# A change to a kernel

A Trainium2 kernel in raw Bass. Each change is traced through the code before it is run; then its result is given, and at the end why.

## The inputs

From the reference program:

~~~python
D_MODEL = 1024
BATCH = 1
SEQ = 256
DEPTH = 2
HEAD_DIM = 64
SWA_Q_HEADS = 8
SWA_KV_HEADS = 2
SWA_G = SWA_Q_HEADS // SWA_KV_HEADS
DSA_Q_HEADS = 8
DSA_KV_HEADS = 1
DSA_G = DSA_Q_HEADS // DSA_KV_HEADS
IDX_HEADS = 8
IDX_DIM = 32
TOPK_MAX = 256
WINDOW = 128
BLOCK = 128
ROPE_THETA = 10000.0
PLE_DIM = 256
MIX_WIDTH = (SWA_Q_HEADS + DSA_Q_HEADS) * HEAD_DIM
D_FF = -(-(8 * D_MODEL) // (3 * 256)) * 256
DN_ALPHA = (2 * DEPTH) ** 0.25
DN_BETA = (8 * DEPTH) ** -0.25
LN_EPS = 1e-5
NEG = -1e30
IN_SIZES = (SWA_Q_HEADS * HEAD_DIM, SWA_KV_HEADS * HEAD_DIM, SWA_KV_HEADS * HEAD_DIM,
            DSA_Q_HEADS * HEAD_DIM, DSA_KV_HEADS * HEAD_DIM, DSA_KV_HEADS * HEAD_DIM,
            IDX_HEADS * IDX_DIM, IDX_DIM, IDX_HEADS)
IN_COLS = sum(IN_SIZES)
MEM_LEN = 256
MLA_HEADS = 8
MLA_NOPE = 64
MLA_ROPE = 32
MLA_V = 64
MLA_Q_RANK = 384
MLA_KV_RANK = 256
ROPE_BASE = 10000.0
NSA_HEADS = 8
NSA_KV_HEADS = 2
NSA_GROUP = NSA_HEADS // NSA_KV_HEADS
NSA_DH = 64
def setup_inputs(seed=0):
    out = dict(first_inputs(seed))
    for name, value in second_inputs(seed + 1).items():
        if name != "x":
            out[name + "_2"] = value
    return out
def setup_inputs(seed=0):
    import zlib
    import numpy as np
    out = dict(_drawn_inputs(seed))
    spreads = {}
    factors = {'attn_sinks': 8.0,
     'idx_k_g': 7.342,
     'idx_k_b': 8.0,
     'ln_in_g_2': 2.711,
     'ln_mem_g_2': 8.0,
     'ln_mem_b_2': 5.586,
     'mla_cq_g_2': 8.0,
     'mla_ckv_g_2': 8.0,
     'nsa_pe_k_2': 8.0,
     'nsa_w1_k_2': 3.11,
     'nsa_b1_k_2': 8.0,
     'nsa_w2_k_2': 3.294,
     'nsa_pe_v_2': 8.0,
     'nsa_b1_v_2': 8.0,
     'ffn_conv_b_2': 6.466}
    for name, (base, spread) in spreads.items():
        noise = np.random.default_rng([zlib.crc32(name.encode()), seed]).standard_normal(out[name].shape)
        drawn = base * np.exp(spread * noise) if base else spread * noise
        out[name] = __import__('jax').numpy.asarray(drawn.astype(out[name].dtype))
    for name, factor in factors.items():
        out[name] = (out[name] * factor).astype(out[name].dtype)
    return out
~~~

## The kernel

This version passes the check below. Parts that the changes do not touch are left out, as marked.

~~~python
from contextlib import ExitStack
import math
import numpy as np
import concourse.bass as bass
from concourse import mybir
F32 = mybir.dt.float32
F32R = mybir.dt.float32r
I32 = mybir.dt.int32
ALU = mybir.AluOpType
ACT = mybir.ActivationFunctionType
AX = mybir.AxisListType
P = 128
S = 256
NT = S // P
D = 1024
KD = D // P
L = 2
TC = 256
FF = 2816
FS = FF // TC
H = 8
DH = 64
# ... lines 23 to 25 left out
MASKED = -1e31
NEG = -1e30
TAKEN = -3e38
TOPK = min(256, S // 4)
LOWEST = -3.4e38
QA, KA, VA, QB, KB, VB, QI, KI, WI, IN1 = 0, 512, 640, 768, 1280, 1344, 1408, 1664, 1696, 1704
IN1_GROUPS = ((KB, IN1), (QB, KB), (QA, 512), (512, QB))
CQ, CKV, KR, NQ, KC, KSL, VSL, KWN, VWN, GL, IN2 = 0, 384, 640, 672, 1184, 1440, 1568, 1696, 1824, 1952, 1976
IN2_GROUPS = ((0, 512), (512, 1024), (1024, 1536), (1536, IN2))
QR, KVR = 384, 256
XR = 2 * NT
# ... lines 37 to 43 stand in the diff
HI_STEPS = {1: (7, 8, 9), 2: (10, 11, 13)}
LO_STEPS = {1: (8, 9, 10), 2: (12, 13, 14)}
XQ_HALF = (20, 30)
# ... lines 47 to 49 left out
NL = 5
NW = 3
SWA, DSA, SLC, WIN, MLA = "swa", "dsa", "slc", "win", "mla"
def constants():
# ... lines 54 to 56 left out
    causal = np.where(diag, MASKED, 0.0)
# ... lines 58 to 108 left out
        tiles.append(((2, "kv", lm, k), rows(w["xa_wkv_2"][lm])[:, :, k * TC:(k + 1) * TC]))
# ... lines 110 to 117 left out
        by_groups(1, "pg", l, rows(w["w_pg"][l]), halves)
# ... lines 119 to 157 left out
    both = [(q, t) for q in range(head, n - tail) for t in range(NT)]
# ... lines 159 to 167 left out
    for _, _, _, t in units:
        for _ in range(2):
# ... lines 170 to 177 left out
def build(nc, w, c, out):
    tiles, ti, geo = plan_tiles(w)
# ... lines 180 to 211 left out
    def memory_slot(block, l, step):
        if step not in slots[block]:
            return None
        return FIRST_HALF[block, l] + slots[block].index(step)
# ... lines 216 to 220 left out
    with ExitStack() as ctx:
        def sb(name, shape, dt=F32):
            return ctx.enter_context(nc.sbuf_tensor(name, [P] + shape, dt))
        def sem(name):
            return ctx.enter_context(nc.semaphore(name))
        with nc.sbuf_tensor("raw", [P, NL, 2048], F32) as raw:
# ... lines 227 to 230 left out
        with nc.sbuf_tensor("sy", [P, 2, 2048], F32) as sy:
# ... lines 232 to 236 left out
        r1 = sb("r1", [4096])
        r2 = sb("r2", [4608])
        with nc.sbuf_tensor("r3r", [P, 4096], F32R) as r3r:
# ... lines 240 to 244 left out
        with nc.sbuf_tensor("cblocks", [P, 2560], F32) as cblocks:
# ... lines 246 to 248 left out
        causal = sb("causal", [S])
# ... lines 250 to 253 left out
        cos64 = sb("cos64", [NT, 64])
        sin64 = sb("sin64", [NT, 64])
# ... lines 256 to 266 left out
        wi_s = sb("wi_s", [NT, H])
        top8 = sb("top8", [8])
# ... lines 269 to 273 left out
        memT = sb("memT", [KD, S])
# ... lines 275 to 293 left out
        psw = ctx.enter_context(nc.psum_tensor("psw", [P, 4, 512], F32))
        psa = ctx.enter_context(nc.psum_tensor("psa", [P, 4, 512], F32))
# ... lines 296 to 301 left out
        tile_done = sem("tile_done")
# ... lines 303 to 329 left out
        proj_ready = sem("proj_ready")
        ki_var = sem("ki_var")
# ... lines 332 to 343 stand in the diff
        mix_hi = sem("mix_hi")
        mix_ready = sem("mix_ready")
# ... lines 346 to 387 left out
        kv_part = sem("kv_part")
        kv_staged = sem("kv_staged")
# ... lines 390 to 406 left out
        iscore = r3[:, 13 * S:13 * S + NT * S].rearrange("p (t k) -> p t k", t=NT)
        dmask = r2[:, NT * 13 * P:NT * 13 * P + NT * S].rearrange("p (t k) -> p t k", t=NT)
        memory = xraw[:].rearrange("p (t d) -> p t d", t=NT)
        gb2 = r3[:, 0:2 * D].rearrange("p (i d) -> p i d", i=2)
        soft = sy[:].rearrange("p b (h k) -> p b h k", h=H)
# ... lines 412 to 418 stand in the diff
        between_stage = pt[:, 3, :].rearrange("p (b c) -> p b c", b=2)
        stage = [r1[:, 3584:4096].rearrange("p (b c) -> p b c", b=2), gb[:, 1, 512:1024].rearrange("p (b c) -> p b c", b=2)]
# ... lines 421 to 454 left out
        def place(buf, i):
# ... lines 456 to 461 left out
        def tile_view(buf, i):
            return tile_flat(buf, i).rearrange("p (k c) -> p k c", k=tiles[i][1].shape[1])
        def loaded(i):
            if i in extra:
                return extra_loaded, 16 * (extra_use[i] + 1)
            return tile_loaded[seq[i] % NL], 16 * (seq[i] // NL + 1)
        def bank2(ps, b):
            return ps[:, b, :].rearrange("p (t c) -> p t c", t=2)
# ... lines 470 to 475 left out
        def bci(ap, n):
            return ap.unsqueeze(2).broadcast_to([P, ap.shape[1], n])
        norms = {}
        def add_norm(key, g, b, place=gb):
# ... lines 480 to 543 left out
        for l in range(L):
# ... lines 545 to 547 left out
            for i, kv in enumerate("kv"):
                add_param(0, b1_row(l, i), w[f"nsa_b1_{kv}_2"][l])
                add_param(0, pe_row(l, i), w[f"nsa_pe_{kv}_2"][l].rearrange("c d -> (c d)"))
# ... lines 551 to 557 stand in the diff
        def _(sp):
            for j, vec in enumerate((w["ln_in_g"], w["ln_in_b"])):
                sp.dma_start(gb_row[:, j, :], vec.rearrange("(o d) -> o d", o=1)).then_inc(gb_loaded, 16)
            sp.dma_start(xtok[:, 0, :], w["x"][0, 0:P, :]).then_inc(x_loaded[0], 16)
            sp.dma_start(ident[:], c["ident"]).then_inc(ident_loaded, 16)
            def load_gb(key):
# ... lines 564 to 566 left out
                elif x["n"]:
                    sp.wait_ge(x_ready, XR * max(z["n"] + 1 for z in norms.values() if z["place"] is gb and z["n"] < x["n"]))
                sp.dma_start(x["place"][:, 0, :], x["g"].partition_broadcast(P)).then_inc(gb_loaded, 16)
                sp.dma_start(x["place"][:, 1, :], x["b"].partition_broadcast(P)).then_inc(gb_loaded, 16)
# ... lines 571 to 605 left out
                sp.dma_start(tile_view("raw", i), tiles[i][1]).then_inc(loaded(i)[0], 16)
# ... lines 607 to 620 left out
        def _(pe):
# ... lines 622 to 637 left out
            def token_stage(block, name, l, n, ready, head, tail, free=lambda g, t: None, before={}):
                for q, t in passes(n, head, tail):
                    if (q, t) in before:
                        before[(q, t)]()
                    key = (block, name, l, q)
                    g, k0, whole = geo[key]
                    wh, wl = take(key)
                    kt, cols = wh.shape[1], wh.shape[2]
                    if k0 == 0:
                        free(g, t)
                    tok = slice(t * P, (t + 1) * P)
                    for kk in range(kt):
                        k = k0 + kk
                        turns_ready(ready, t, k)
                        ins = product(token_bank(g, t)[:, 0:cols], xhi[:, k, tok], xlo[:, k, tok], wh[:, kk, :],
                                      wl[:, kk, :], k == 0, k == KD - 1)
                    if t == 1:
                        ins.then_inc(tile_done, 1)
                    elif whole:
                        ins.then_inc(part_done, 1)
# ... lines 658 to 677 left out
            def by_features_wide(key, bank0, free, ready=None):
                wh, wl = take(key)
                for ch in range(TC // P):
                    bank = psw[:, bank0 + ch, :]
# ... lines 682 to 693 left out
            def by_features_by_token(keys, ready, read, turns):
# ... lines 695 to 706 left out
                for i, key in enumerate(keys):
# ... lines 708 to 716 left out
                    ins.then_inc(tile_done, 1)
            def norm_turns(key, t, src=xtok, staged=None):
                for b in range(2):
                    if staged is not None:
                        pe.wait_ge(kv_staged, staged + b + 1)
                    pe.wait_ge(x_ready, XR * norms[key]["n"] + 2 * t + b + 1)
                    for kk in range(4):
                        k = 4 * b + kk
                        ins = pe.transpose(turned_bank(t, b)[:, kk, :], src[:, t, k * P:(k + 1) * P], ident[:])
                    ins.then_inc(mem_turned if key[1] == "mem" else act_turned, 1)
# ... lines 727 to 733 left out
            def memory_half(n, out=psa[:, 3, 0:TC]):
                key, half = (2, "kv", n // 16, n // 2 % 8), n % 2
                pe.wait_ge(*loaded(ti[key]))
                weight, piece = tile_view("raw", ti[key]), slice(half * P, (half + 1) * P)
                for k in range(KD):
                    if key[3] < 4:
                        ins = pe.matmul(out, weight[:, k, piece], memT[:, k, :], start=k == 0, stop=k == KD - 1)
# ... lines 741 to 746 stand in the diff
            def attention(block, l, qT, kT, v, first_values=lambda t: None, filler=lambda step: None):
                first = 2 * unit0(block, l)
                count = 2 * sum(1 for x in units if x[0] == block and x[1] == l)
                for i in range(first, first + count + 3):
                    if i < first + count:
                        u, hf = divmod(i, 2)
                        kind, t = units[u][2:]
                        nk = (t + 1) * P
                        if i >= 2:
                            pe.wait_ge(smax_done, i - 1)
                        for b in range(2):
                            for a in range(2):
                                h = a * 4 + hf * 2 + b
                                ins = pe.matmul(psw[:, 2 * (i % 2) + a, b * S:b * S + nk],
                                                qT(kind, h, t), kT(kind, h, nk), start=True, stop=True)
# ... lines 762 to 772 stand in the diff
                        n = i - 3
                        u, hf = divmod(n, 2)
# ... lines 775 to 808 left out
            def ffn(block, l, f0, norm_key, behind_up=lambda: None, first_free=lambda bank: None, turns=None):
# ... lines 810 to 820 left out
                for s in range(FS):
# ... lines 822 to 840 left out
                    for j in down_steps(s):
# ... lines 842 to 844 left out
                        ins.then_inc(tile_done, 1)
                for t in range(NT):
                    for half in range(2):
                        ins = down(FS - 2, t, half)
                    if t == 1:
                        ins.then_inc(tile_done, 1)
                    for half in range(2):
                        ins = down(FS - 1, t, half)
                        ins.then_inc(tile_done if t == 1 and half == 1 else part_done, 1)
# ... lines 854 to 863 left out
            for l in range(L):
                x_in = (1, "in", 0) if l == 0 else (1, "2", l - 1)
                pe.wait_ge(p_ready, l + 1)
                pe.wait_ge(*loaded(ti[(1, "pp", l, 0)]))
                weight = tile_view("raw", ti[(1, "pp", l, 0)])
                for t in range(NT):
                    if t and l:
                        norm_turns(x_in, 0)
                    for half in range(2):
                        for kk in range(2):
                            tok = slice(t * P, (t + 1) * P)
                            col = slice(half * 512, (half + 1) * 512)
                            ins = pe.matmul(psw[:, 2 * t + half, :], pT[l][:, kk, tok], weight[:, kk, col],
# ... lines 877 to 885 stand in the diff
                    nk = (t + 1) * P
                    for h in range(H):
                        pr = slice(32 * (h % 4), 32 * (h % 4) + 32)
                        ins = pe.matmul(psa[:, h % 4, (h // 4) * S:(h // 4) * S + nk],
                                        headT[pr, 10 + h // 4, t * P:(t + 1) * P], headT[pr, 12, 0:nk],
                                        start=True, stop=True)
                    ins.then_inc(iscores_done, 1)
# ... lines 893 to 905 left out
                def first_heads():
                    if l == 0:
                        pe.wait_ge(mem_ready, KD)
                    pe.wait_ge(qki_roped, NT * (l + 1))
                    head_turns(0)
                    head_turns(1)
# ... lines 912 to 917 stand in the diff
                    else:
                        pe.wait_ge(proj_ready, 8 * l + 2 * (g - 2) + t + 1)
# ... lines 920 to 950 stand in the diff
                def gate_read(bank):
                    pe.wait_ge(pg_exp, 4 * l + (1, 3, 2, 4)[bank])
# ... lines 953 to 956 left out
            for l in range(L):
# ... lines 958 to 961 left out
                def second_turns():
# ... lines 963 to 965 left out
                    if l == 0:
                        pe.wait_ge(kv_staged, BORDER_HALF + 2)
# ... lines 968 to 986 left out
                for q in range(5):
# ... lines 988 to 993 left out
                    for kk in range(2):
                        for t in range(NT):
                            if q < 2:
                                src = nqp[:, t, (2 * q + kk) * P:(2 * q + kk + 1) * P]
                            elif q == 2:
                                c0 = (KSL, KWN)[kk]
                                src = proj2[:, t, c0:c0 + P]
                            else:
                                src = kdup[:, t, 2 * (q - 3) + kk, :, :].rearrange("p e d -> p (e d)")
# ... lines 1003 to 1028 left out
                    w1 = tile_view("raw", ti[key])
# ... lines 1030 to 1149 left out
        def _(act):
# ... lines 1151 to 1164 left out
            def turned_hi(key, t, hi=xhi):
                for b in range(2):
                    act.wait_ge(act_turned, 4 * turn[key] + 2 * t + b + 1)
                    nc.scalar.activation(hi[:, 4 * b:4 * b + 4, t * P:(t + 1) * P], turned_bank(t, b),
                                         ACT.Copy).then_inc(act_hi, 1)
            def mixed_hi(key):
                for b in range(4):
                    act.wait_ge(act_turned, 4 * turn[key] + b + 1)
                    nc.scalar.activation(xhi[:, 2 * b:2 * b + 2, :], bank2(psa, b), ACT.Copy).then_inc(act_hi, 1)
            def evict(block, name, l, n, head, copy, before={}, behind={}):
                for q, t in passes(n, head, 0):
                    key = (block, name, l, q)
                    g, _, whole = geo[key]
                    if (q, t) in before:
                        before[(q, t)]()
                    if whole:
                        if t == 0:
                            act.wait_ge(part_done, part[(block, name, l, g)])
                        else:
                            act.wait_ge(tile_done, ti[key] + 1)
# ... lines 1185 to 1201 left out
            def ffn_low(block, l, s, i):
                act.wait_ge(tile_done, ti[(block, "gu"[i], l, s)] + 1)
                nc.scalar.activation(low_part[:, i], psw[:, 2 * i:2 * i + 2, S:2 * S], ACT.Copy).then_inc(low_out, 1)
            def p_out(l, bank):
                act.wait_ge(p_turned, l + 1)
                nc.scalar.activation(pT[l], bank2(psw, bank), ACT.Copy).then_inc(p_ready, 1)
            def memory_store(n, place, src=psa[:, 3, 0:TC]):
                if n % 2:
                    act.wait_ge(tile_done, ti[(2, "kv", n // 16, n // 2 % 8)] + 1)
                else:
                    act.wait_ge(kv_part, n // 2 + 1)
                if n >= 2:
                    act.wait_ge(kv_stored[n % 2], 16 * (n // 2))
                nc.scalar.activation(place, src, ACT.Copy).then_inc(kv_staged, 1)
                act.wait_ge(kv_staged, n + 1)
                act.dma_start(kv_halves[n], place).then_inc(kv_stored[n % 2], 16)
            def attention(block, l, filler=lambda step: None):
                first = 2 * unit0(block, l)
                count = 2 * sum(1 for x in units if x[0] == block and x[1] == l)
                for i in range(first, first + count + 3):
                    if i - 3 >= first and i % 2 == 0:
                        kind, t = units[(i - 3) // 2][2:]
                        if kind != SLC:
                            j = mix_part(kind, t)
                            act.wait_ge(pv_done, i - 2)
                            nc.scalar.activation(xhi[:, 2 * j - 2 * t:2 * j - 2 * t + 4, t * P:(t + 1) * P],
                                                 psa[:, 2, :].rearrange("p (k s) -> p k s", k=4),
                                                 ACT.Copy).then_inc(mix_hi, 1)
                    if i < first + count:
                        u, hf = divmod(i, 2)
                        kind, t = units[u][2:]
                        nk = (t + 1) * P
                        act.wait_ge(smax_done, i + 1)
# ... lines 1235 to 1238 left out
                        for b in range(2):
                            for a in range(2):
                                h = a * 4 + hf * 2 + b
                                ins = nc.scalar.activation(soft[:, u % 2, h, 0:nk], soft[:, u % 2, h, 0:nk], ACT.Exp,
                                                           bias=nmx[:, u % 2, h:h + 1], scale=1.0,
                                                           accum_out=den[:, u % 2, h:h + 1])
                        ins.then_inc(exp_done, 1)
# ... lines 1246 to 1252 stand in the diff
                            act.wait_ge(pt_done, m + 1)
                            if m >= 4:
                                owner = max(x for x in range(len(chunk0) - 1) if chunk0[x] <= m - 4)
                                act.wait_ge(pv_done, owner + 1)
                            nc.scalar.activation(pt[:, m % 4, :], psa[:, m % 2, :], ACT.Copy).then_inc(pt_ready, 1)
                    if i - first in HI_STEPS[block]:
                        serve(memory_key(block, l, HI_STEPS[block].index(i - first)))
            for dst, src in angle_dmas:
                act.dma_start(dst, src).then_inc(angles_loaded, 16)
            for j in range(2):
                for half in range(2):
                    act.wait_ge(gb_spread, 2 * j + half + 1)
                    nc.scalar.activation(gb[:, j, half * 512:(half + 1) * 512], (psa if j == 0 else psw)[:, 2 + half, :],
                                         ACT.Copy).then_inc(gb_ready, 1)
# ... lines 1267 to 1271 left out
            for l in range(L):
                x_in = (1, "in", 0) if l == 0 else (1, "2", l - 1)
                for t in range(NT):
                    for half in range(2):
                        if t and half:
                            act.wait_ge(tile_done, ti[(1, "pp", l, 0)] + 1)
                        else:
                            act.wait_ge(pp_part, 3 * l + 2 * t + half + 1)
                        nc.scalar.activation(ple[:, t, half * 512:(half + 1) * 512], psw[:, 2 * t + half, :],
                                             ACT.Copy).then_inc(pp_ready, 1)
# ... lines 1282 to 1289 left out
                def heads_out(q):
                    act.wait_ge(heads_turned, 8 * l + q + 1)
# ... lines 1292 to 1305 stand in the diff
                        act.wait_ge(params_turned, 1)
                        for j, n in enumerate(param_rows):
                            ins = nc.scalar.activation(pcol[:, j, 0:n], psa[:, 2 + j // 4, (j % 4) * P:(j % 4) * P + n],
                                                       ACT.Copy)
                        ins.then_inc(params_ready, 1)
                def memory_out():
                    if l == 0:
                        act.wait_ge(params_ready, 1)
                        act.wait_ge(mem_turned, 2 * NT)
                        for k in range(KD):
                            nc.scalar.activation(memT[:, k, :].rearrange("p (t s) -> p t s", t=NT),
                                                 psa[:, k // 4:4:2, (k % 4) * P:(k % 4) * P + P], ACT.Identity,
                                                 bias=pcol[:, 0, mem_row + KD + k:mem_row + KD + k + 1],
                                                 scale=pcol[:, 0, mem_row + k:mem_row + k + 1]).then_inc(mem_ready, 1)
# ... lines 1320 to 1333 stand in the diff
                def gate_exp_out(g, t):
                    nc.scalar.activation(egate[:, 2 * g + t, :], token_bank(g, t), ACT.Exp,
                                         scale=-1.0).then_inc(pg_exp, 1)
                evict(1, "pg", l, 4, 3, gate_exp_out, {(1, 0): lambda: turned_hi((1, "1", l), 1)})
# ... lines 1338 to 1354 left out
            for l in range(L):
# ... lines 1356 to 1394 left out
                for t in range(NT):
                    kv = psw[:, 2 * t:2 * t + 2, :].rearrange("p b (h c) -> p (b h) c", h=4)
# ... lines 1397 to 1488 left out
        def _(dve):
# ... lines 1490 to 1541 left out
            def rope(x, cos, sin, t1, t2, writes):
                nh, wd = x.shape[1], x.shape[2]
                hw = wd // 2
                v.tensor_tensor(t1, x, bc(cos, nh), ALU.mult)
                v.tensor_tensor(t2[:, :, 0:hw], x[:, :, hw:wd], bc(sin[:, 0:hw], nh), ALU.mult)
                v.tensor_tensor(t2[:, :, hw:wd], x[:, :, 0:hw], bc(sin[:, hw:wd], nh), ALU.mult)
                dve.drain()
                for o, sel in writes:
                    ins = v.tensor_tensor(o, sel(t1), sel(t2), ALU.add)
                return ins
# ... lines 1552 to 1676 left out
            def angles():
# ... lines 1678 to 1694 left out
                for j in range(2):
                    src = angs[:, 0, :]
                    for cc in (c1, c2, c3):
                        v.scalar_tensor_tensor(out=angs[:, 4 + j, :], in0=angs[:, 1 + j, :], scalar=-cc, in1=src,
                                               op0=ALU.mult, op1=ALU.add)
                        src = angs[:, 4 + j, :]
# ... lines 1701 to 1727 left out
            for l in range(L):
                serve((1, "pp", l, 0))
                if l == 0:
# ... lines 1731 to 1739 left out
                    for t in range(NT):
                        v.tensor_scalar(vare[:, t:t + 1], meanvar[:, t, 1:2], LN_EPS, None, ALU.add).then_inc(ln_var, 1)
                    for t in range(NT):
                        scaled[0] += 1
                        dve.wait_ge(ln_rstd, scaled[0])
                        for half in range(2):
# ... lines 1746 to 1762 stand in the diff
                    if q < 6:
                        serve((1, "in", l, q))
                    if q == 1:
                        if l == 0:
                            dve.wait_ge(consts_loaded, 16 * n_const_dmas)
                        dve.wait_ge(proj_ready, 8 * l + 2)
# ... lines 1769 to 1774 left out
                        v.tensor_scalar(vare[:, 0:NT], meanvar[:, :, 1], LN_EPS, None, ALU.add).then_inc(ki_var, 1)
# ... lines 1776 to 1786 left out
                    if q == 2:
                        for t in range(NT):
                            x = proj1[:, t, QI:QI + 288].rearrange("p (h d) -> p h d", h=9)
                            a = t1[:, 0:288].rearrange("p (h d) -> p h d", h=9)
                            b = t2[:, 0:288].rearrange("p (h d) -> p h d", h=9)
                            rope(x, cos32[:, t, :], sin32[:, t, :], a, b, [
                                (roped[:, t, 10 * P:12 * P].rearrange("p (h d) -> p h d", h=8), lambda z: z[:, 0:8, :]),
                                (roped[:, t, 12 * P:13 * P].rearrange("p (h d) -> p h d", h=4),
# ... lines 1795 to 1801 stand in the diff
                            x = proj1[:, t, QB:QB + 576].rearrange("p (h d) -> p h d", h=9)
                            a = t1[:, 0:576].rearrange("p (h d) -> p h d", h=9)
                            b = t2[:, 0:576].rearrange("p (h d) -> p h d", h=9)
                            rope(x, cos64[:, t, :], sin64[:, t, :], a, b, [
                                (roped[:, t, 5 * P:9 * P].rearrange("p (r a d) -> p a r d", a=2, d=DH),
                                 lambda z: z[:, 0:8, :].rearrange("p (a r) d -> p a r d", a=2)),
                                (roped[:, t, 9 * P:10 * P].rearrange("p (h d) -> p h d", h=2),
                                 lambda z: z[:, 8:9, :].broadcast_to([P, 2, DH]))]).then_inc(qkb_roped, 1)
# ... lines 1810 to 1840 stand in the diff
                sc = DH ** -0.5
                attention(1, l, mask, {SWA: sc, DSA: sc}, top)
                residual_norm(1, "o", l, (1, "1", l), False, (1, "pg", l, 0))
# ... lines 1844 to 1855 left out
                for s in range(FS + 1):
                    f = FS * l + s
                    if s < FS:
# ... lines 1859 to 1866 left out
                        if s >= 3:
                            dve.wait_ge(tile_done, ti[(1, "d", l, s - 3)] + 1)
# ... lines 1869 to 1891 left out
            for l in range(L):
                for k in range(8):
                    serve((2, "in", l, k))
                    if k == 3:
                        dve.wait_ge(proj2_ready, 8 * l + 4)
                        for j, (c0, n) in enumerate(((CQ, QR), (CKV, KVR))):
                            for t in range(NT):
                                src = proj2[:, t, c0:c0 + n]
# ... lines 1900 to 2068 left out
        def _(pool):
# ... lines 2070 to 2077 left out
            def attention(block, l):
                first = 2 * unit0(block, l)
                count = 2 * sum(1 for x in units if x[0] == block and x[1] == l)
                for i in range(first, first + count):
                    u, hf = divmod(i, 2)
                    nk = (units[u][3] + 1) * P
# ... lines 2084 to 2092 left out
            for l in range(L):
                pool.wait_ge(ki_var, l + 1)
                g.tensor_tensor(rstd[:, 0:NT], vare[:, 0:NT], mhalf[:, 0:NT], ALU.pow).then_inc(ki_rstd, 1)
                t1 = pt[:, 1:3, :].rearrange("p a b -> p (a b)")[:, 0:640].rearrange("p (h d) -> p h d", h=10)
                t2 = pt[:, 2:4, :].rearrange("p a b -> p (a b)")[:, 384:1024].rearrange("p (h d) -> p h d", h=10)
                x = proj1[:, 0, QA:QA + 640].rearrange("p (h d) -> p h d", h=10)
                for h0, h1 in ((0, H), (H, H + 2)):
                    pool.wait_ge(proj_ready, 8 * l + (5 if h0 == 0 else 7))
                    n, hs = h1 - h0, slice(h0, h1)
                    g.tensor_tensor(t1[:, hs], x[:, hs], bc(cos64[:, 0, :], n), ALU.mult)
                    g.tensor_tensor(t2[:, hs, 0:32], x[:, hs, 32:64], bc(sin64[:, 0, 0:32], n), ALU.mult)
                    g.tensor_tensor(t2[:, hs, 32:64], x[:, hs, 0:32], bc(sin64[:, 0, 32:64], n), ALU.mult)
                    pool.drain()
# ... lines 2106 to 2115 stand in the diff
                    for _ in range(2 if l == L - 1 else 1):
                        norm_scale([t])
# ... lines 2118 to 2157 left out
~~~

## The check

Each version is built for the chip and then run in the instruction-level simulator with its race detector on. The run must end, and the outputs must be finite and agree with the reference within bounds. A version can fail by a data race, a semaphore race, a deadlock, NaN or inf, wrong values, a read of memory that it has not written, or a refusal by the build. The simulator fills memory that was never written with NaN and refuses most reads of bytes that still belong to an earlier tile.

## Change 1, to the kernel above

~~~diff
--- before.py
+++ after.py
@@ -37,7 +37,10 @@
 NC = 15
 MD = 96
 KVW = 160
-SLOTS1 = (1, 2, 3, 5, 7, 9)
+SLOTS1 = (1, 2, 4, 6, 8, 10)
+PIECES1 = (-1, 1, 1, 2, 3, 4, 5, 6, 7, 8, 9, 10)
+TOP_FIRST = (0, 3, 5)
+TOP_STEPS = {0: (0, 5, 6), 1: (0, 6, 8), 2: (1, 0, 2), 3: (1, 2, 4), 4: (1, 4, 6), 5: (1, 6, 8)}
 SLOTS2 = (0, 3, 5, 9, 11, 13)
 FIRST_HALF = {(1, 0): 0, (1, 1): 6, (2, 0): 14, (2, 1): 24}
 BORDER_HALF = 12
@@ -332,12 +335,13 @@
         ki_rstd = sem("ki_rstd")
         qki_roped = sem("qki_roped")
         qkb_roped = sem("qkb_roped")
+        qa_roped = [sem(f"qa_roped{t}") for t in range(NT)]
         qka_roped = [sem(f"qka_roped{t}") for t in range(NT)]
         heads_turned = sem("heads_turned")
         heads_ready = sem("heads_ready")
         iscores_done = sem("iscores_done")
         relu_done = sem("relu_done")
-        icomb_done = sem("icomb_done")
+        isum_ready = sem("isum_ready")
         scores_done = sem("scores_done")
         smax_done = sem("smax_done")
         exp_done = sem("exp_done")
@@ -412,7 +416,7 @@
         proj1 = r1[:, 0:NT * IN1].rearrange("p (t c) -> p t c", t=NT)
         roped = r2[:, 0:NT * 13 * P].rearrange("p (t c) -> p t c", t=NT)
         headT = r3[:, 0:13 * S].rearrange("p (b s) -> p b s", b=13)
-        relu = sy[:, 1, :].rearrange("p (h k) -> p h k", h=H)
+        relus = [sy[:, 1, :].rearrange("p (h k) -> p h k", h=H), cblocks[:, 0:2048].rearrange("p (h k) -> p h k", h=H)]
         ple = rt[:].rearrange("p (t d) -> p t d", t=NT)
         ptok = pt[:, 0, :].rearrange("p (t d) -> p t d", t=NT)
         pT = [cblocks[:, 2048:2560].rearrange("p (k s) -> p k s", k=2), r3[:, 0:512].rearrange("p (k s) -> p k s", k=2)]
@@ -551,7 +555,8 @@
             for j in range(3):
                 add_param(1 + 2 * l + j // 2, 44 * (j % 2), w["ffn_conv_w_2"][l, j])
             add_param(2 + 2 * l, 44, w["ffn_conv_b_2"][l])
-        head_groups = [(10, 11), (12,), (5, 6), (7, 8), (9,), (0, 1), (2, 3), (4,)]
+        head_groups = [(10, 11), (12,), (0, 1), (2, 3), (4,), (5, 6), (7, 8), (9,)]
+        head_banks = [(psa, 0), (psa, 1), (psw, 0), (psw, 2), (psw, 3), (psa, 0), (psa, 1), (psa, 2)]
         n_const_dmas, n_param_dmas = len(const_dmas), len(param_dmas)
         block = ctx.enter_context(nc.Block())
         @block.sync
@@ -741,6 +746,25 @@
                     else:
                         ins = pe.matmul(out, memT[:, k, piece], weight[:, k, :], start=k == 0, stop=k == KD - 1)
                 ins.then_inc(tile_done if half else kv_part, 1)
+            def memory_pieces(l, step):
+                for p in range(2 * len(SLOTS1)):
+                    if PIECES1[p] != step:
+                        continue
+                    n, part_ = FIRST_HALF[1, l] + p // 2, p % 2
+                    key, half = (2, "kv", n // 16, n // 2 % 8), n % 2
+                    out = psa[:, 3, half * TC:(half + 1) * TC]
+                    if part_ == 0:
+                        pe.wait_ge(*loaded(ti[key]))
+                        if n >= 2:
+                            pe.wait_ge(kv_staged, n - 1)
+                    weight, piece = tile_view("raw", ti[key]), slice(half * P, (half + 1) * P)
+                    for k in range(4 * part_, 4 * part_ + 4):
+                        if key[3] < 4:
+                            ins = pe.matmul(out, weight[:, k, piece], memT[:, k, :], start=k == 0, stop=k == KD - 1)
+                        else:
+                            ins = pe.matmul(out, memT[:, k, piece], weight[:, k, :], start=k == 0, stop=k == KD - 1)
+                    if part_:
+                        ins.then_inc(tile_done if half else kv_part, 1)
             def memory_between(n, banks):
                 for half in range(2):
                     memory_half(n + half, banks[:, 2 + half, 0:TC])
@@ -762,11 +786,13 @@
                         ins.then_inc(scores_done, 1)
                     if i > first:
                         filler(i - first)
-                    n = memory_slot(block, l, i - first)
-                    if n is not None:
-                        if n:
+                    if block == 1:
+                        memory_pieces(l, i - first)
+                    else:
+                        n = memory_slot(block, l, i - first)
+                        if n is not None:
                             pe.wait_ge(kv_staged, n)
-                        memory_half(n)
+                            memory_half(n)
                     if i == first:
                         filler(0)
                     if i - 3 >= first:
@@ -877,9 +903,10 @@
                                             start=kk == 0, stop=kk == 1)
                         ins.then_inc(tile_done if t and half else pp_part, 1)
                 def head_turns(q):
+                    bank, place = head_banks[q]
                     for j, b in enumerate(head_groups[q]):
                         for t in range(NT):
-                            ins = pe.transpose((psa if q < 2 else psw)[:, q % 4, j * S + t * P:j * S + (t + 1) * P],
+                            ins = pe.transpose(bank[:, place, j * S + t * P:j * S + (t + 1) * P],
                                                roped[:, t, b * P:(b + 1) * P], ident[:])
                     ins.then_inc(heads_turned, 1)
                 def index_scores(t):
@@ -912,6 +939,14 @@
                 def first_scores():
                     pe.wait_ge(heads_ready, 8 * l + 2)
                     index_scores(0)
+                def query_heads():
+                    for t in range(NT):
+                        pe.wait_ge(qa_roped[t], l + 1)
+                    pe.wait_ge(proj_ready, 8 * l + 6)
+                    head_turns(2)
+                    head_turns(3)
+                    pe.wait_ge(relu_done, NT * l + 1)
+                    index_scores(1)
                 def bank_free(g, t):
                     if g < 2:
                         pe.wait_ge(pp_ready, 4 * l + 2 * t + g + 1)
@@ -920,31 +955,33 @@
                 token_stage(1, "in", l, 7, x_in, 3, 0, bank_free,
                             {(2, 0): lambda: norm_turns(x_in, 1), (3, 0): param_turns,
                              (4, 0): memory_turns, (5, 0): first_heads,
-                             (6, 0): first_scores})
-                pe.wait_ge(relu_done, NT * l + 1)
-                index_scores(1)
+                             (6, 0): first_scores, (6, 1): query_heads})
+                pe.wait_ge(relu_done, NT * (l + 1))
+                memory_pieces(l, -1)
                 pe.wait_ge(proj_ready, 8 * (l + 1))
-                for q in range(2, 8):
-                    if q == 2:
-                        pe.wait_ge(qkb_roped, NT * (l + 1))
-                    if q == 5:
-                        for t in range(NT):
-                            pe.wait_ge(qka_roped[t], l + 1)
-                    if q >= 6:
-                        pe.wait_ge(heads_ready, 8 * l + q - 3)
+                for t in range(NT):
+                    pe.wait_ge(qka_roped[t], l + 1)
+                head_turns(4)
+                pe.wait_ge(qkb_roped, NT * (l + 1))
+                for q in range(5, 8):
                     head_turns(q)
-                pe.wait_ge(heads_ready, 8 * (l + 1))
-                pe.wait_ge(relu_done, NT * (l + 1))
+                pe.wait_ge(heads_ready, 8 * l + 5)
+                def heads_read(step):
+                    if step == 2:
+                        pe.wait_ge(heads_ready, 8 * (l + 1))
                 b0 = {SWA: 0, DSA: 5}
                 attention(
                     1, l,
                     lambda kind, h, t: headT[64 * (h // 4):64 * (h // 4) + 64, b0[kind] + h % 4, t * P:(t + 1) * P],
                     lambda kind, h, nk: headT[64 * (h // 4):64 * (h // 4) + 64, b0[kind] + 4, 0:nk],
                     lambda kind, h, kb: (proj1[:, kb, VA + DH * (h // 4):VA + DH * (h // 4) + DH] if kind == SWA
-                                         else proj1[:, kb, VB:VB + DH]))
-                pe.wait_ge(kv_staged, FIRST_HALF[1, l] + len(SLOTS1))
+                                         else proj1[:, kb, VB:VB + DH]),
+                    filler=heads_read)
+                def second_norm_turns():
+                    pe.wait_ge(kv_staged, FIRST_HALF[1, l] + len(SLOTS1))
+                    norm_turns((1, "1", l), 1)
                 token_stage(1, "o", l, 4, (1, "mix", l), 0, 3, before={(3, 1): lambda: norm_turns((1, "1", l), 0)})
-                token_stage(1, "pg", l, 4, (1, "1", l), 3, 0, before={(2, 0): lambda: norm_turns((1, "1", l), 1)})
+                token_stage(1, "pg", l, 4, (1, "1", l), 3, 0, before={(2, 0): second_norm_turns})
                 def next_p():
                     pe.wait_ge(ffn_summed, 2 * FS * (l + 1) - 1)
                     p_turns(l + 1, 0)
@@ -1246,7 +1283,9 @@
                     filler(i - first)
                     half = memory_slot(block, l, i - first)
                     if half is not None:
-                        memory_store(half, stage[block - 1][:, half % 2, :])
+                        bank_half = half % 2 if block == 1 else 0
+                        memory_store(half, stage[block - 1][:, half % 2, :],
+                                     psa[:, 3, bank_half * TC:(bank_half + 1) * TC])
                     if first <= i - 2 < first + count:
                         n = i - 2
                         for m in range(chunk0[n], chunk0[n + 1]):
@@ -1292,14 +1331,12 @@
                     grp = head_groups[q]
                     nb = len(grp)
                     nc.scalar.activation(headT[:, grp[0]:grp[0] + nb, :],
-                                         bank2(psa if q < 2 else psw, q % 4)[:, 0:nb, :], ACT.Copy).then_inc(heads_ready, 1)
+                                         bank2(*head_banks[q])[:, 0:nb, :], ACT.Copy).then_inc(heads_ready, 1)
                 def rectified(t):
                     nk = (t + 1) * P
                     act.wait_ge(iscores_done, NT * l + t + 1)
-                    if t == 1:
-                        act.wait_ge(icomb_done, NT * l + 1)
                     for j in range(4):
-                        ins = nc.scalar.activation(relu[:, j:8:4, 0:nk], bank2(psa, j)[:, :, 0:nk], ACT.Relu)
+                        ins = nc.scalar.activation(relus[t][:, j:8:4, 0:nk], bank2(psa, j)[:, :, 0:nk], ACT.Relu)
                     ins.then_inc(relu_done, 1)
                 def params_out():
                     if l == 0:
@@ -1320,14 +1357,18 @@
                 def first_heads_out():
                     heads_out(0)
                     heads_out(1)
+                def query_heads_out():
+                    heads_out(2)
+                    heads_out(3)
+                    rectified(1)
                 def proj_out(g, t):
                     c0, c1 = IN1_GROUPS[g]
                     nc.scalar.activation(proj1[:, t, c0:c1], token_bank(g, t)[:, 0:c1 - c0],
                                          ACT.Copy).then_inc(proj_ready, 1)
                 evict(1, "in", l, 7, 3, proj_out, {(1, 0): second_tokens},
-                      {(2, 1): params_out, (3, 1): memory_out, (4, 1): first_heads_out, (5, 1): lambda: rectified(0)})
-                rectified(1)
-                for q in range(2, 8):
+                      {(2, 1): params_out, (3, 1): memory_out, (4, 1): first_heads_out, (5, 1): lambda: rectified(0),
+                       (6, 0): query_heads_out})
+                for q in range(4, 8):
                     heads_out(q)
                 attention(1, l)
                 around_norm(1, "o", l, (1, "1", l), False, (1, "pg", l, 0))
@@ -1746,17 +1787,26 @@
                             h = slice(half * 512, (half + 1) * 512)
                             v.tensor_scalar(memory[:, t, h], memory[:, t, h], meanvar[:, t, 0:1], rstd[:, t:t + 1],
                                             ALU.subtract, ALU.mult).then_inc(x_ready, 1)
-                def index_sum(t):
+                def first_index_sum():
+                    dve.wait_ge(relu_done, NT * l + 1)
+                    sc = iscore[:, 0, 0:P]
+                    for h in range(H):
+                        v.scalar_tensor_tensor(out=sc, in0=relus[0][:, h, 0:P], scalar=wi_s[:, 0, h:h + 1],
+                                               in1=causal[:, P:S] if h == 0 else sc, op0=ALU.mult, op1=ALU.add)
+                        dve.drain()
+                def top_rounds(t, r0, r1):
                     nk = (t + 1) * P
-                    dve.wait_ge(relu_done, NT * l + t + 1)
                     sc = iscore[:, t, 0:nk]
-                    cm = causal[:, S - nk:S]
-                    for h in range(H):
-                        ins = v.scalar_tensor_tensor(out=sc, in0=relu[:, h, 0:nk], scalar=wi_s[:, t, h:h + 1],
-                                                     in1=cm if h == 0 else sc, op0=ALU.mult, op1=ALU.add)
-                        if h < H - 1:
-                            dve.drain()
-                    ins.then_inc(icomb_done, 1)
+                    for _ in range(r0, r1):
+                        v.max(out=top8[:], in_=sc)
+                        dve.drain()
+                        v.match_replace(out=sc, in_to_replace=top8[:], in_values=sc, imm_value=TAKEN)
+                        dve.drain()
+                    if r1 == TOPK // 8:
+                        v.tensor_scalar(dmask[:, t, 0:nk], sc, TAKEN / 2, MASKED, ALU.is_gt, ALU.mult)
+                        dve.drain()
+                        v.tensor_tensor(dmask[:, t, 0:nk], dmask[:, t, 0:nk], causal[:, S - nk:S], ALU.add)
+                        dve.drain()
                 t1 = sy[:, 0, 0:640]
                 t2 = sy[:, 0, 640:1280]
                 for q in range(7):
@@ -1795,7 +1845,14 @@
                                  lambda z: z[:, 8:9, :].broadcast_to([P, 4, 32]))]).then_inc(qki_roped, 1)
                             dve.drain()
                     if q == 5:
-                        index_sum(0)
+                        dve.wait_ge(proj_ready, 8 * l + 6)
+                        rope(proj1[:, 1, QA:QA + 512].rearrange("p (h d) -> p h d", h=8), cos64[:, 1, :], sin64[:, 1, :],
+                             t1[:, 0:512].rearrange("p (h d) -> p h d", h=8),
+                             t2[:, 0:512].rearrange("p (h d) -> p h d", h=8), [
+                                 (roped[:, 1, 0:4 * P].rearrange("p (r a d) -> p a r d", a=2, d=DH),
+                                  lambda z: z.rearrange("p (a r) d -> p a r d", a=2))]).then_inc(qa_roped[1], 1)
+                        first_index_sum()
+                        top_rounds(0, TOP_FIRST[0], TOP_FIRST[1])
                     if q == 4:
                         dve.wait_ge(proj_ready, 8 * l + 4)
                         for t in range(NT):
@@ -1810,31 +1867,18 @@
                             dve.drain()
                 dve.wait_ge(proj_ready, 8 * (l + 1))
                 dve.drain()
-                rope(proj1[:, 1, QA:QA + 640].rearrange("p (h d) -> p h d", h=10), cos64[:, 1, :], sin64[:, 1, :],
-                     t1.rearrange("p (h d) -> p h d", h=10), t2.rearrange("p (h d) -> p h d", h=10), [
-                         (roped[:, 1, 0:4 * P].rearrange("p (r a d) -> p a r d", a=2, d=DH),
-                          lambda z: z[:, 0:8, :].rearrange("p (a r) d -> p a r d", a=2)),
-                         (roped[:, 1, 4 * P:5 * P].rearrange("p (h d) -> p h d", h=2),
-                          lambda z: z[:, 8:10, :])]).then_inc(qka_roped[1], 1)
+                rope(proj1[:, 1, KA:KA + 128].rearrange("p (h d) -> p h d", h=2), cos64[:, 1, :], sin64[:, 1, :],
+                     t1[:, 0:128].rearrange("p (h d) -> p h d", h=2), t2[:, 0:128].rearrange("p (h d) -> p h d", h=2), [
+                         (roped[:, 1, 4 * P:5 * P].rearrange("p (h d) -> p h d", h=2), lambda z: z)]).then_inc(qka_roped[1], 1)
                 serve((1, "in", l, 6))
-                index_sum(1)
                 dve.drain()
+                top_rounds(0, TOP_FIRST[1], TOP_FIRST[2])
                 def top(step):
-                    if step >= 6:
-                        return
-                    t, part_ = divmod(step, 3)
-                    nk = (t + 1) * P
-                    sc = iscore[:, t, 0:nk]
-                    for _ in range((part_ + 1) * (TOPK // 8) // 3 - part_ * (TOPK // 8) // 3):
-                        v.max(out=top8[:], in_=sc)
-                        dve.drain()
-                        v.match_replace(out=sc, in_to_replace=top8[:], in_values=sc, imm_value=TAKEN)
-                        dve.drain()
-                    if part_ == 2:
-                        v.tensor_scalar(dmask[:, t, 0:nk], sc, TAKEN / 2, MASKED, ALU.is_gt, ALU.mult)
-                        dve.drain()
-                        v.tensor_tensor(dmask[:, t, 0:nk], dmask[:, t, 0:nk], causal[:, S - nk:S], ALU.add)
-                        dve.drain()
+                    if step in TOP_STEPS:
+                        t, r0, r1 = TOP_STEPS[step]
+                        if t and r0 == 0:
+                            dve.wait_ge(isum_ready, l + 1)
+                        top_rounds(t, r0, r1)
                 def mask(kind, h, t):
                     nk = (t + 1) * P
                     return band[:, S - nk:S] if kind == SWA else dmask[:, t, 0:nk]
@@ -2106,10 +2150,20 @@
                     if h0 == 0:
                         g.tensor_tensor(roped[:, 0, 0:4 * P].rearrange("p (r a d) -> p a r d", a=2, d=DH),
                                         t1[:, 0:8, :].rearrange("p (a r) d -> p a r d", a=2),
-                                        t2[:, 0:8, :].rearrange("p (a r) d -> p a r d", a=2), ALU.add)
+                                        t2[:, 0:8, :].rearrange("p (a r) d -> p a r d", a=2),
+                                        ALU.add).then_inc(qa_roped[0], 1)
                     else:
                         g.tensor_tensor(roped[:, 0, 4 * P:5 * P].rearrange("p (h d) -> p h d", h=2),
                                         t1[:, 8:10, :], t2[:, 8:10, :], ALU.add).then_inc(qka_roped[0], 1)
+                pool.wait_ge(qki_roped, NT * (l + 1))
+                pool.wait_ge(relu_done, NT * (l + 1))
+                z = relus[1]
+                g.tensor_tensor(z, z, bci(wi_s[:, 1, :], S), ALU.mult)
+                for n in (4, 2, 1):
+                    pool.drain()
+                    g.tensor_tensor(z[:, 0:n], z[:, 0:n], z[:, n:2 * n], ALU.add)
+                pool.drain()
+                g.tensor_tensor(iscore[:, 1, :], z[:, 0, :], causal[:], ALU.add).then_inc(isum_ready, 1)
                 attention(1, l)
                 norm_scale()
                 for t in range(NT):
~~~

### Trace

1. Hunks in order.
- H1: `SLOTS1` shifts; new `PIECES1`, `TOP_FIRST`, `TOP_STEPS`.
- H2: semaphores `qa_roped[t]` added, `icomb_done` becomes `isum_ready`.
- H3: `relus[0]` = `sy[:,1]`, `relus[1]` = `cblocks[:,0:2048]`.
- H4: `head_groups` reordered; `head_banks` gives q0..q7 = psa0, psa1, psw0, psw2, psw3, psa0, psa1, psa2.
- H5, H6: `memory_pieces` writes halves of `psa[:,3]` in two parts of four matmuls.
- H7: `head_turns` uses `head_banks`.
- H8, H9: `query_heads` before pass (6,1); waits before attention changed; `heads_read`; the `kv_staged` wait moves into `second_norm_turns`.
- H10: ACT store reads `psa[:,3,bank_half*TC:...]`.
- H11, H12: ACT `heads_out`, `rectified`, `query_heads_out`.
- H13 to H15: DVE index sum for t=0, split rope, `top_rounds`.
- H16: Pool increments `qa_roped[0]` and sums `relus[1]` into `iscore[:,1]`.

2. Schedule of `memory_pieces`, l=0, with n = p//2 and half = n%2:
- p0: step -1, n0 part 0; p1: step 1, n0 part 1, `kv_part` +1.
- p2: step 1, n1 part 0; p3: step 2, n1 part 1, `tile_done` +1.
- p4, p5: n2 at steps 3, 4. p6, p7: n3 at 5, 6. p8, p9: n4 at 7, 8. p10, p11: n5 at 9, 10.
ACT stores at `SLOTS1`: n0 at 1, n1 at 2, n2 at 4, n3 at 6, n4 at 8, n5 at 10. Each store step equals the step of its last piece. `TOP_STEPS` runs to step 5; with DSA and SWA units for two token tiles, count is 8 and the steps are 0 to 10, so step 10 is reached.

3. Do two accumulation groups overlap in bank 3? PE order is n0p0, n0p1, n1p0, n1p1, n2p0 and so on. Each `start=k == 0` comes after the previous group's k=7. The Trainium skill, PSUM — Partial Sum Buffer, states that a first matmul clears bits, not data, over the bank, and that matmuls complete in program order. The finished half keeps its data. Attention between the parts uses psw for scores, `psa[:, m % 2]` for transposes and `psa[:,2]` for the mix copy, so no printed line starts a group in bank 3.

4. Can PE write bank 3 while ACT reads it? `psa` is `[P,4,512]` fp32, so `psa[:,3]` is one 2 KiB bank. Columns 0:256 and 256:512 are the same bank on all 128 partitions.
- Before the change PE waited `kv_staged >= n` before writing half n, so store n-1 was complete.
- Now the wait is `if n >= 2: pe.wait_ge(kv_staged, n - 1)`, which covers only stores up to n-2.
- Step 1, l=0: p1 increments `kv_part` to 1. p2 follows at once with only `loaded(...)` to wait on, since n=1 skips the wait, and issues four matmuls into `psa[:,3,256:512]`.
- ACT at step 1 runs `memory_store(0)`: `act.wait_ge(kv_part, 1)`, then copies `psa[:,3,0:256]`.
- No semaphore orders that read with p2's matmuls. p2 does not wait on `kv_staged`, and ACT waits only on p1.
- Middle trip: n2 part 0 at step 3 waits `kv_staged >= 1` and writes 0:256, while store 1 reads 256:512. Scores at step 3 wait `smax_done >= i-1`, a DVE signal, and no printed line ties that to ACT's step-2 store.
- l=1: n=7 waits `kv_staged >= 6`, while store 6 is the seventh increment, so the gap recurs.
The same PSUM page says a TensorE write and a ScalarE read on one bank and quadrant collide even at disjoint columns, and that the guard belongs on the bank, not the address. This is an unordered bank conflict in the printed lines.

5. Same-byte reuse in bank 3: n2 overwrites the columns of n0 after `kv_staged >= 1`, which is store 0's copy. The bytes themselves are ordered. p0 at step -1 follows `pe.wait_ge(relu_done, NT * (l + 1))`, so the relu reads of psa0 to psa3 are finished.

6. Head banks.
- q2 and q3 write psw0 and psw2 before pass (6,1), after `proj_ready >= 8l+6`, which covers groups 0 to 2 for both t. The mapping of `token_bank` is left out, so whether group 3 sits in psw1 and psw3 is not shown.
- q4 writes psw3 after `proj_ready >= 8(l+1)`.
- q5 to q7 write psa0 to psa2 after `relu_done >= 2(l+1)`.
- `index_scores(1)` waits `relu_done >= NT*l+1`, so the t=0 relu has left psa.
- Scores at step 0 write psw0 and psw1 after `heads_ready >= 8l+5`, so copies q2 to q4 are done, and these are the SWA blocks 0 to 4.
- `heads_read(2)` runs after the step-2 scores. Step 2 is unit 1; its kind comes from `units`, which is left out.
- The probability transposes into psa0 and psa1 lie in left-out lines; if they start at step 2, the filler's wait precedes them.

7. Deadlock around `query_heads`?
- PE before (6,1) needs `qa_roped[1]`. DVE gives it at q==5 after `proj_ready >= 8l+6`, which ACT gives at (5,1).
- DVE's `first_index_sum` waits on `relu_done` from `rectified(0)`, behind (5,1).
- `serve((1,"in",l,6))` stands after `dve.wait_ge(proj_ready, 8 * (l + 1))`, unchanged in position, though that count needs tile 6 to be finished; `serve` is left out, so this is not resolved further.
- ACT behind (6,0) waits `heads_turned` 3 and 4 and then `iscores_done`, all issued by PE before its (6,1) matmuls.
- Pool gives `qa_roped[0]` after `proj_ready >= 8l+5`.
No cycle appears in the printed lines.

8. DVE scratch. The new rope at q==5 reuses `t1` and `t2` after the q==4 ropes, which end in `dve.drain()`. The final rope is preceded by a drain. `first_index_sum` drains after every step, so `top_rounds` reads a finished `sc`. Rounds for t=0 are 0-3, 3-5, 5-6, 6-8, eight in all with `TOPK // 8` = 8. For t=1 they are 0-2, 2-4, 4-6, 6-8. `dmask[:,0]` is made at step 1 and `dmask[:,1]` at step 5.

9. Pool sum. Operands are SBUF only, which is legal for GpSimd. It waits on `relu_done` for `z` and on `qki_roped` for `wi_s`; the writer of `wi_s` is left out. Drains separate the dependent steps. The tree 4, 2, 1 sums eight heads and adds `causal[:]`, matching the old `causal[:, S - nk:S]` with nk=256. DVE waits `isum_ready >= l+1` at step 2. Other users of `cblocks[:,0:2048]` are not printed. The dropped `icomb_done` wait guarded one shared buffer, and there are now two.

10. Moved `kv_staged` wait. Store n5 reads `psa[:,3,256:512]` at step 10. PE now enters the "o" stage and `norm_turns(..., 0)` without that wait. `token_bank` and `turned_bank` are left out; the wait's new place suggests only t=1 uses psa3, which is not shown.

11. Weighing. The one fault shown in printed lines is step 4: the PE write into the upper half of psa bank 3 is unordered with ACT's read of the lower half, first at attention step 1 of layer 0. Both are released by the same `kv_part` increment. Steps 6 and 10 leave further possible races. A pass remains possible if the detector compares bytes only, since step 5 closes the byte-level reuse. The forecast is a data race by PSUM bank conflict.

Verdict before the run: it fails with a data race (chance of passing: 30 in 100).

### Result

The version failed with a data race.

~~~text
PsumBankConflict: PSUM bank conflict (core 0): Activation READ(psa) and the earlier PE WRITE(psa) both use PSUM bank 7, partitions 0-31, and nothing orders them: the earlier instruction is PE instruction #315 and engine Activation is only synchronized with PE instructions through #303.
Prior Instruction I-997 :  PE Matmult out=[dt.float32@psa_set+1792:[[2048, 128], [1, 256]]] in=[dt.float32@memT_set+1792:[[2048, 128], [1, 256]], dt.float32@raw_set+8064:[[10240, 128], [1, 128]]] start_tensor_calc=False stop_tensor_calc=True tile_size=(128, 128) tile_position=(0, 0)  update:S[tile_done]++1
Current Instruction I-9642 : ACT Activation wait:S[kv_part]>=1 out=[dt.float32@r1_set+3584:[[4096, 128], [1, 256]]] in=[dt.float32@psa_set+1536:[[2048, 128], [1, 256]], 0, 1, 0] func=ActivationFunctionType.Copy  update:S[kv_staged]++1
~~~

## Trying a fix

Step 4 found it. The PE write at `psa_set+1792` is half 1's last matmul; Activation's `kv_part`-released read at `+1536` is store 0, ordered only through #303. A repair must make each half await the preceding store, and start half 1 one step after store 0.

~~~diff
--- before.py
+++ after.py
@@ -39,5 +39,5 @@
 KVW = 160
 SLOTS1 = (1, 2, 4, 6, 8, 10)
-PIECES1 = (-1, 1, 1, 2, 3, 4, 5, 6, 7, 8, 9, 10)
+PIECES1 = (-1, 1, 2, 2, 3, 4, 5, 6, 7, 8, 9, 10)
 TOP_FIRST = (0, 3, 5)
 TOP_STEPS = {0: (0, 5, 6), 1: (0, 6, 8), 2: (1, 0, 2), 3: (1, 2, 4), 4: (1, 4, 6), 5: (1, 6, 8)}
@@ -756,6 +756,6 @@
                     if part_ == 0:
                         pe.wait_ge(*loaded(ti[key]))
-                        if n >= 2:
-                            pe.wait_ge(kv_staged, n - 1)
+                        if n:
+                            pe.wait_ge(kv_staged, n)
                     weight, piece = tile_view("raw", ti[key]), slice(half * P, (half + 1) * P)
                     for k in range(4 * part_, 4 * part_ + 4):
~~~

Every half after the first now starts only after the previous copy has left bank 3, in both layers. Waits fall at steps 2, 3, 5, 7 and 9, each one step behind its store, so ACT's `pv_done` wait at an even step is met before PE blocks. `kv_part` and `tile_done` counts stay unchanged. The left-out users of `cblocks` and of the moved norm turn could still hide a second race, but a pass is more likely. Chance of passing: 75 in 100.

The patched version passed the check.

The pass confirms that the wait for every preceding store closes the bank conflict; the patched version was not run on a chip. It cures the fault. It gives up filling one half of bank 3 while the other is copied, and piece 2 at step 1. The cause's "must" overreaches for "start half 1 one step after store 0": the printed lines show no cycle at step 1, and neither hunk was run alone. It also overreaches for making each half await the preceding store: a different bank, or the opposite order between the write and the read, would satisfy the rule too. The list of steps at which the waits fall leaves out layer 1's piece 0, which waits at step -1 for store 5; `second_norm_turns` has already awaited that count in layer 0.

## Why change 1 failed

The rule that decides the case is the Trainium skill's, PSUM — Partial Sum Buffer: two engines on one bank and quadrant must be ordered even at disjoint columns. On a chip an overlap in time raises `PSUM_COLLISION` and the reader mostly gets wrong data. Before the change, `pe.wait_ge(kv_staged, n)` protected these lines, holding each half after the first until the preceding store was complete.

The trace in hindsight. Step 4 decided it with the right cause. It named piece 2 as the writer; the message names the last matmul of piece 3, in the same unguarded group. One phrase in step 11 is false: "Both are released by the same `kv_part` increment". Only ACT waits on `kv_part`; piece 2 waits on `loaded(...)` and simply follows in PE order.

The result settles that the detector checks banks, not bytes alone. Steps 6, 7, 9 and 10 rested on left-out lines, and step 2 inferred count 8. The patched version leaves the lines of those four steps as the change wrote them, the moved `kv_staged` wait of step 10 included, and passes, so the check finds no fault there.

To carry over. When a change double-buffers matmul outputs inside PSUM and relaxes the wait by one slot, compute the bank of each half. Two column halves of one 512-column fp32 bank share its quadrants, so PE's write and the other half's reader still need an order, in either direction, or a different bank.
